# A change to a kernel

A Trainium2 kernel in Tile for eight cores. Each change is traced through the code before it is run; then its result is given, and at the end why.

## The inputs

From the reference program:

~~~python
D_MODEL = 1024
BATCH = 1
SEQ = 256
DEPTH = 2
N_MIXERS = 2
N_SSM_LAYERS = (DEPTH + 1) // 2
N_ATTN_LAYERS = DEPTH // 2
SSM_WIDTH = D_MODEL
SSM_GROUP = 16
SSM_GROUPS = SSM_WIDTH // SSM_GROUP
SSM_STATE = 64
DT_MIN = 1e-3
DT_MAX = 1e-1
HEAD_DIM = 128
N_HEADS = D_MODEL // HEAD_DIM
ATTN_WIDTH = N_HEADS * HEAD_DIM
ROT_DIM = HEAD_DIM // 4
ROPE_THETA = 500000.0
MOBA_BLOCK = 256
MOBA_TOPK = 3
Q_CHUNK = 128
NORM_EPS = 1e-6
kernel_name = "hybrid_s5_moba_interleaved"
~~~

The reference program's inputs, by name, type and shape, before any split over the cores:

~~~text
x: bfloat16 [1, 256, 1024]
norm_g: bfloat16 [2, 1024]
ssm_w_in: bfloat16 [1, 1024, 2048]
ssm_a_re: bfloat16 [1, 64, 64]
ssm_a_im: bfloat16 [1, 64, 64]
ssm_log_dt: bfloat16 [1, 64]
ssm_b_re: bfloat16 [1, 64, 64, 16]
ssm_b_im: bfloat16 [1, 64, 64, 16]
ssm_c_re: bfloat16 [1, 64, 16, 64]
ssm_c_im: bfloat16 [1, 64, 16, 64]
ssm_d: bfloat16 [1, 1024]
ssm_w_glu: bfloat16 [1, 1024, 1024]
ssm_b_glu: bfloat16 [1, 1024]
ssm_w_out: bfloat16 [1, 1024, 1024]
attn_w_in: bfloat16 [1, 1024, 4096]
attn_q_gain: bfloat16 [1, 128]
attn_k_gain: bfloat16 [1, 128]
attn_w_out: bfloat16 [1, 1024, 1024]
~~~

## The kernel

This version passes the check below.

~~~python
import math
from concourse import mybir
import concourse.bass as bass
A = mybir.AluOpType
AF = mybir.ActivationFunctionType
F32 = mybir.dt.float32
BF = mybir.dt.bfloat16
HF = mybir.dt.float16
I32 = mybir.dt.int32
X = mybir.AxisListType.X
EPS = 1e-6
MAGIC = 12582912.0
TWO_PI = 6.2831845
T = 4
NCH = 256 // T
HC = NCH // 2
NP = T + 1
def input_shard_spec():
    S = ("core_a", "core_b", "hbm")
    return {
        "x": (None, None, S),
        "norm_g": (None, S),
        "ssm_a_re": (None, S, None),
        "ssm_a_im": (None, S, None),
        "ssm_log_dt": (None, S),
        "ssm_b_re": (None, S, None, None),
        "ssm_b_im": (None, S, None, None),
        "ssm_c_re": (None, S, None, None),
        "ssm_c_im": (None, S, None, None),
        "ssm_d": (None, S),
        "ssm_w_glu": (None, None, S),
        "ssm_b_glu": (None, S),
        "ssm_w_out": (None, None, S),
        "attn_w_out": (None, None, S),
    }
def bc(ap, axis, shape):
    return ap.unsqueeze(axis).broadcast_to(shape)
def kernel(tc, ins, outs):
    nc = tc.nc
    V, S, G, PE, SY = nc.vector, nc.scalar, nc.gpsimd, nc.tensor, nc.sync
    out = outs[0]
    D = mybir.DependencyInfo(mybir.DependencyClass.Sync, mybir.DependencyReason.DATA)
    with tc.sbuf_pool(name="sb", bufs=1) as sb, tc.psum_pool(name="ps", bufs=1) as pp:
        def st(name, shape, dt=F32):
            return sb.tile(shape, dt, name=name)
        def pt(name, shape, tag, dt=F32):
            return pp.tile(shape, dt, name=name, tag="b%d" % tag)
        def ex(name, dt=HF):
            return [st(name + str(b), [128, 8, 128], dt) for b in range(2)]
        x_all, y_all, y2_all, h_all, o_all, f_all = ex("x_all"), ex("y_all"), ex("y2_all"), ex("h_all"), ex("o_all"), ex("f_all", BF)
        ssx_all = st("ssx_all", [128, 8, 2])
        ssh_all = [st("ssh_all%d" % b, [128, 8, 1]) for b in range(2)]
        shared = [t[:] for t in x_all + y_all + y2_all + h_all + o_all + f_all + ssh_all] + [ssx_all[:]]
        with tc.manual_schedule(), tc.collective(replica_groups=[list(range(8))], sems=15, shared_outs=shared) as cc:
            seq = [0]
            def gather(dst, src, repeat="R p f -> S p R f", sizes=None):
                n = seq[0]
                seq[0] += 1
                cc.remote_dma_broadcast_einops(dst, src, remote_sem=cc.sems[n], repeat=repeat, sizes=sizes)
                trig = cc.last_trigger
                cc.wait_inc(cc.sems[n], 16, acquire=[dst])
                return trig
            def gather_rows(dst, src):
                return gather(dst, src, "R (q k) f -> S (R q) k f", {"k": 8})
            def after(ins_, trg):
                tc.add_manual_dep(ins_.ins, trg.ins.name, D, reason="after send")
            def groups4(name):
                return ins[name][0].rearrange("(i g) p -> (g p) i", g=2)
            ldt, mk = st("ldt", [1, 8], BF), st("mk", [1, 2, 128], BF)
            x_nat = st("x_nat", [128, 2, 128], BF)
            ng = st("ng", [128, 2], BF)
            lib, lrb = st("lib", [128, 4], BF), st("lrb", [128, 4], BF)
            Bn = [st("Bn%d" % r, [128, 4, 16], BF) for r in range(2)]
            def load_b(eng, r):
                eng.dma_start(out=Bn[r][:], in_=ins["ssm_b_im" if r else "ssm_b_re"][0].rearrange("(i g) p c -> (g p) i c", g=2))
            S.preload_act_table_set("exp_and_others")
            SY.dma_start(out=lrb[:], in_=groups4("ssm_a_re"))
            S.dma_start(out=x_nat[:], in_=ins["x"][0].rearrange("(b p) n -> p b n", p=128))
            S.dma_start(out=lib[:], in_=groups4("ssm_a_im"))
            S.dma_start(out=ldt[:], in_=ins["ssm_log_dt"][:, :])
            S.dma_start(out=ng[:], in_=ins["norm_g"].rearrange("l p -> p l"))
            pid = SY.partition_id()
            w_u, w_z = ([st("w_%s%d" % (n, j), [128, 4, 128], BF) for j in range(2)] for n in "uz")
            wsrc = ins["ssm_w_in"][0].rearrange("(p k) (h n) -> p h k n", p=128, h=2)
            def load_win(t, h, j):
                return SY.dma_start(out=t[j][:], in_=wsrc[:, h, 4 * j:4 * j + 4, bass.ds(pid * 128, 128)])
            Cn = [st("Cn%d" % r, [128, 64], BF) for r in range(2)]
            for j in range(2):
                load_win(w_u, 0, j)
            load_b(SY, 1)
            load_b(SY, 0)
            db, bg = st("db", [128, 1], BF), st("bg", [128, 1], BF)
            SY.dma_start(out=db[:], in_=ins["ssm_d"].rearrange("l p -> p l"))
            SY.dma_start(out=bg[:], in_=ins["ssm_b_glu"].rearrange("l p -> p l"))
            wrm = st("wrm", [128, 512], BF)
            V.memset(wrm[:], 0.0)
            ident, idh = st("ident", [128, 128], BF), st("idh", [128, 128], HF)
            V.memset(ident[:], 1.0)
            rfi, pos, pcol = st("rfi", [128, 16]), st("pos", [128, 2]), st("pcol", [128, 2], I32)
            cst, rf = st("cst", [128, 16]), st("rf", [128, 16])
            V.memset(cst[:, 9:10], -math.log(2 * math.pi))
            V.memset(mk[:], 0.0)
            for g in range(2):
                V.memset(mk[:, g, 64 * g:64 * g + 64], 1.0)
            kmp, kmr = st("kmp", [128, NP]), st("kmr", [128, NCH])
            G.affine_select(out=ident[:], in_=ident[:], compare_op=A.is_equal, fill=0.0, base=0,
                            pattern=[[-1, 128]], channel_multiplier=1)
            G.iota(rfi[:], pattern=[[1, 16]], base=0, channel_multiplier=0, allow_small_or_imprecise_dtypes=True)
            G.iota(pos[:], pattern=[[128, 2]], base=0, channel_multiplier=1, allow_small_or_imprecise_dtypes=True)
            G.iota(kmp[:], pattern=[[1, NP]], base=0, channel_multiplier=0, allow_small_or_imprecise_dtypes=True)
            G.iota(kmr[:], pattern=[[T, NCH]], base=0, channel_multiplier=0, allow_small_or_imprecise_dtypes=True)
            G.iota(pcol[:, 0:1], pattern=[[0, 1]], base=0, channel_multiplier=1)
            for r, n in ((0, "ssm_c_re"), (1, "ssm_c_im")):
                G.dma_start(out=Cn[r][:], in_=ins[n][0].rearrange("g c p -> (g c) p"))
            S.activation(rf[:], rfi[:], AF.Exp, scale=-math.log(500000.0) / 16.0, bias=cst[:, 9:10])
            ra, rt = st("ra", [128, 2, 2, 16]), st("rt", [128, 2, 16])
            for b in range(2):
                G.tensor_scalar(ra[:, 1, b], rf[:], pos[:, b:b + 1], None, op0=A.mult)
            G.tensor_scalar(rt[:], ra[:, 1], MAGIC, MAGIC, op0=A.add, op1=A.subtract)
            G.tensor_tensor(ra[:, 1], ra[:, 1], rt[:], op=A.subtract)
            V.memset(cst[:, 0:4], math.e)
            V.memset(cst[:, 4:8], -0.5)
            V.memset(cst[:, 8:9], math.pi / 2)
            V.memset(cst[:, 10:11], EPS / 2)
            V.tensor_copy(idh[:], ident[:])
            W = [st("W%d" % r, [128, T, 4, 2, 16], BF) for r in range(2)]
            tb = [st("tb%d" % b, [128, 2, 128], HF) for b in range(2)]
            cmask = st("cmask", [128, 128], BF)
            Vt = st("Vt", [128, NP, 2, 4, 2, 16], BF)
            Kl = st("Kl", [128, T, 32], BF)
            MT = st("MT", [128, 2, 4, NCH])
            Sb = st("Sb", [128, 2, 4, NCH + 2], BF)
            mag = st("mag", [128, NP, 4])
            for r in range(2):
                V.memset(W[r][:], 0.0)
            V.memset(mag[:, 0], 1.0)
            def warm(t, n):
                for _ in range(n):
                    PE.matmul(t[:], wrm[:, 0:128], wrm[:], start=True, stop=True)
            def bank(name, tag, n):
                t = pt(name, [128, 512], tag)
                warm(t, n)
                return t[:, 0:128]
            V.memset(Sb[:, :, :, 0:2], 0.0)
            V.memset(Vt[:], 0.0)
            dt_, lrdt, phi, t0, t1, den, rden, ivr, ivi = (st("sm%d" % j, [128, 4])[:] for j in range(9))
            u_ps = [pt("u_ps%d" % b, [128, 512], 4 + b) for b in range(2)]
            warm(u_ps[0], 5)
            xt_ps = pt("xt_ps", [128, 2, 128], 0, BF)
            dt_ps = pt("dt_ps", [128, 4], 1)
            xg = [st("xg%d" % b, [128, 128], HF) for b in range(2)]
            ssx = st("ssx", [128, 2])
            scr, scr2 = st("scr", [128, 128], BF), st("scr2", [128, 128], BF)
            for b in range(2):
                PE.transpose(xt_ps[:, b], x_nat[:, b], ident[:])
            for g in range(2):
                PE.matmul(dt_ps[:], mk[:, g], ldt[:].rearrange("o (i g) -> o g i", g=2)[:, g], start=(g == 0), stop=(g == 1))
            S.activation(dt_, dt_ps[:], AF.Exp)
            S.preload_act_table_set("trig_and_small")
            for b in range(2):
                V.scalar_tensor_tensor(scr2[:], x_nat[:, b], 1.0, x_nat[:, b], op0=A.mult, op1=A.mult, accum_out=ssx[:, b:b + 1])
            trig = gather(ssx_all[:], ssx[:])
            rs0, rs0b, pmask = st("rs0", [128, 4]), st("rs0b", [128, 2]), st("pmask", [128, 2])
            V.tensor_scalar(phi, lib[:], 1.0 / (2 * math.pi), None, op0=A.mult)
            V.tensor_tensor(den, lrb[:], lrb[:], op=A.mult)
            V.tensor_tensor(lrdt, lrb[:], dt_, op=A.mult)
            V.tensor_tensor(phi, phi, dt_, op=A.mult)
            V.tensor_tensor(t1, lib[:], lib[:], op=A.mult)
            V.tensor_scalar(t0, phi, MAGIC, MAGIC, op0=A.add, op1=A.subtract)
            V.tensor_tensor(den, den, t1, op=A.add)
            V.tensor_tensor(phi, phi, t0, op=A.subtract)
            V.reciprocal(rden, den)
            G.tensor_tensor(mag[:, 1], cst[:, 0:4], lrdt, op=A.pow)
            angp, angpt = st("angp", [128, 2, NP, 4]), st("angpt", [128, NP, 4])
            angr, angrt = st("angr", [128, 2, 4, NCH]), st("angrt", [128, 4, NCH])
            abp = st("abp", [128, 2, NP, 4])
            rotb = st("rotb", [128, 2, 4, NCH], BF)
            rcs = st("rcs", [128, 2, 2, 16])
            V.tensor_tensor(angp[:, 1], bc(phi, 1, [128, NP, 4]), bc(kmp[:], 2, [128, NP, 4]), op=A.mult)
            V.tensor_tensor(ivr, lrb[:], rden, op=A.mult)
            V.tensor_scalar(angpt[:], angp[:, 1], MAGIC, MAGIC, op0=A.add, op1=A.subtract)
            V.tensor_tensor(ivi, lib[:], rden, op=A.mult)
            V.tensor_tensor(angp[:, 1], angp[:, 1], angpt[:], op=A.subtract)
            V.tensor_scalar(xg[0][:], xt_ps[:, 0], ng[:, 0:1], None, op0=A.mult)
            V.tensor_tensor(mag[:, 2], mag[:, 1], mag[:, 1], op=A.mult)
            V.tensor_scalar(xg[1][:], xt_ps[:, 1], ng[:, 0:1], None, op0=A.mult)
            V.tensor_tensor(mag[:, 3:5], mag[:, 1:3], bc(mag[:, 2], 1, [128, 2, 4]), op=A.mult)
            V.tensor_reduce(rs0[:, 0:2], ssx_all[:].rearrange("p r b -> p b r"), axis=X, op=A.add)
            V.tensor_scalar(rs0b[:], rs0[:, 0:2], 1.0 / 1024, EPS, op0=A.mult, op1=A.add)
            gather_rows(x_all[0][:], xg[0][:])
            gather_rows(x_all[1][:], xg[1][:])
            ngf = st("ngf", [128, 1])
            G.tensor_copy(ngf[:], ng[:, 1:2])
            for j in range(2):
                after(load_win(w_z, 1, j), trig)
            w_glu, w_out, w_ao = (st(n, [128, 8, 128], BF) for n in ("w_glu", "w_out", "w_ao"))
            w_at = [st("w_at%d" % q, [128, 8, 2, 128], BF) for q in range(2)]
            asrc = ins["attn_w_in"][0].rearrange("(p k) (q n) -> p q k n", p=128, q=4)
            def load_wat(q, k0=0, k1=8):
                return SY.dma_start(out=w_at[q // 2][:, k0:k1, q % 2], in_=asrc[:, q, k0:k1, bass.ds(pid * 128, 128)])
            SY.dma_start(out=w_glu[:], in_=ins["ssm_w_glu"][0].rearrange("(p k) n -> p k n", p=128))
            gb = st("gb", [128, 2, 128], BF)
            SY.dma_start(out=gb[:, 0], in_=ins["attn_q_gain"][:, :].broadcast_to([128, 128]))
            SY.dma_start(out=gb[:, 1], in_=ins["attn_k_gain"][:, :].broadcast_to([128, 128]))
            SY.dma_start(out=w_out[:], in_=ins["ssm_w_out"][0].rearrange("(p k) n -> p k n", p=128))
            load_wat(0)
            load_wat(1)
            load_wat(2)
            def sincos(dst, ang):
                S.activation(ang[:, 0], ang[:, 1], AF.Abs)
                S.activation(dst[:, 1], ang[:, 1], AF.Sin, scale=TWO_PI)
                S.activation(dst[:, 0], ang[:, 0], AF.Sin, scale=-TWO_PI, bias=cst[:, 8:9])
            sincos(abp, angp)
            mgr, mgi = st("mgr", [128, NP, 4]), st("mgi", [128, NP, 4])
            f1, f2, sF = (st(n, [128, 2, NP, 4]) for n in ("f1", "f2", "sF"))
            Fk = [st("Fk%d" % r, [128, T, 4], BF) for r in range(2)]
            shF = [128, 2, NP, 4]
            G.tensor_tensor(rs0[:, 2:4], rs0b[:], cst[:, 4:6], op=A.pow)
            G.tensor_tensor(angr[:, 1], bc(phi, 2, [128, 4, NCH]), bc(kmr[:], 1, [128, 4, NCH]), op=A.mult)
            V.tensor_tensor(mgr[:], mag[:], bc(ivr, 1, [128, NP, 4]), op=A.mult)
            V.tensor_tensor(mgi[:], mag[:], bc(ivi, 1, [128, NP, 4]), op=A.mult)
            V.tensor_scalar(pcol[:, 1:2], pcol[:, 0:1], 4, 1, op0=A.logical_shift_right, op1=A.bitwise_and)
            V.tensor_tensor(f1[:], abp[:], bc(mgr[:], 1, shF), op=A.mult)
            V.tensor_tensor(f2[:], abp[:], bc(mgi[:], 1, shF), op=A.mult)
            V.tensor_copy(pmask[:, 1:2], pcol[:, 1:2])
            V.tensor_tensor(sF[:, 0], f1[:, 0], f2[:, 1], op=A.add)
            V.tensor_tensor(sF[:, 1], f1[:, 1], f2[:, 0], op=A.subtract)
            V.tensor_scalar(pmask[:, 0:1], pmask[:, 1:2], -1.0, 1.0, op0=A.mult, op1=A.add)
            for r in range(2):
                V.tensor_tensor(Fk[r][:], sF[:, r, 1:], sF[:, r, 0:T], op=A.subtract)
            shW = [128, T, 4, 16]
            wt = [st("wt%d" % j, shW, BF) for j in range(4)]
            Bb = [bc(Bn[r][:], 1, shW) for r in range(2)]
            Fb = [bc(Fk[r][:], 3, shW) for r in range(2)]
            def wcomb(r, op):
                for g in range(2):
                    P0 = slice(64 * g, 64 * g + 64)
                    V.tensor_tensor(W[r][P0, :, :, g], wt[2 * r][P0], wt[2 * r + 1][P0], op=op)
            G.tensor_tensor(wt[2][:], Bb[1], Fb[0], op=A.mult)
            G.tensor_tensor(wt[3][:], Bb[0], Fb[1], op=A.mult)
            V.tensor_tensor(wt[0][:], Bb[0], Fb[0], op=A.mult)
            V.tensor_tensor(wt[1][:], Bb[1], Fb[1], op=A.mult)
            V.tensor_scalar(angrt[:], angr[:, 1], MAGIC, MAGIC, op0=A.add, op1=A.subtract)
            wcomb(0, A.subtract)
            V.tensor_tensor(abp[:], abp[:], bc(mag[:], 1, [128, 2, NP, 4]), op=A.mult)
            wcomb(1, A.add)
            G.tensor_tensor(angr[:, 1], angr[:, 1], angrt[:], op=A.subtract)
            u_n = [st("u_n%d" % b, [128, 128], HF) for b in range(2)]
            uT = st("uT", [128, NCH, T], HF)
            W_ps = [pt("W_ps%d" % r, [128, T, 128], 2 + r, BF) for r in range(2)]
            Wt = [st("Wt%d" % r, [128, T, 128], BF) for r in range(2)]
            uT_ps = [pt("uT_ps%d" % b, [128, 128], 1 if b else 7, HF) for b in range(2)]
            def proj(b):
                for k in range(8):
                    PE.matmul(u_ps[b][:, 0:128], x_all[b][:, k], w_u[k // 4][:, k % 4], start=(k == 0), stop=(k == 7))
            def unorm(b):
                S.activation(u_n[b][:], u_ps[b][:, 0:128], AF.Copy, scale=rs0[:, 2 + b:3 + b])
            def utrans(b):
                PE.transpose(uT_ps[b][:], u_n[b][:], idh[:])
            def ucopy(b):
                S.copy(uT[:, HC * b:HC * b + HC].rearrange("p j t -> p (j t)"), uT_ps[b][:])
            def wtrans(r):
                for k in range(T):
                    PE.transpose(W_ps[r][:, k], W[r][:, k].rearrange("p i g c -> p (i g c)"), ident[:])
            Cm = [st("Cm%d" % r, [128, 2, 64], BF) for r in range(2)]
            C_ps = pt("C_ps", [128, 2, 4, 2, 16], 6, BF)
            Cc = [st("Cc%d" % r, [128, 4, 16], BF) for r in range(3)]
            xg2 = st("xg2", [128, 2, 128])
            def cmask2(r):
                for g in range(2):
                    S.activation(Cm[r][:, g], Cn[r][:], AF.Copy, scale=pmask[:, g:g + 1])
            cmask2(0)
            warm(u_ps[0], 9)
            proj(0)
            unorm(0)
            cmask2(1)
            proj(1)
            unorm(1)
            for r in range(2):
                PE.transpose(C_ps[:, r].rearrange("p i g c -> p (i g c)"), Cm[r][:].rearrange("p g q -> p (g q)"), ident[:])
            utrans(0)
            wtrans(0)
            utrans(1)
            wtrans(1)
            warm(u_ps[0], 2)
            for r in range(2):
                for g in range(2):
                    P0 = slice(64 * g, 64 * g + 64)
                    S.copy(Cc[r][P0], C_ps[P0, r, :, g])
            for g in range(2):
                P0 = slice(64 * g, 64 * g + 64)
                S.activation(Cc[2][P0], C_ps[P0, 0, :, g], AF.Copy, scale=-1.0)
            ucopy(0)
            ucopy(1)
            sincos(rotb, angr)
            V.tensor_copy(Wt[0][:], W_ps[0][:])
            V.tensor_copy(Wt[1][:], W_ps[1][:])
            shV = [128, NP, 4, 16]
            vt = [st("vt%d" % j, shV, BF) for j in range(4)]
            Ab = [bc(abp[:, r], 3, shV) for r in range(2)]
            Cb = [bc(Cc[r][:], 1, shV) for r in range(3)]
            V.tensor_tensor(vt[0][:], Cb[0], Ab[0], op=A.mult)
            V.tensor_tensor(vt[1][:], Cb[1], Ab[1], op=A.mult)
            dbf, dd, hb, zh = st("dbf", [128, 1]), st("dd", [128, 128], BF), st("hb", [128, 1]), st("zh", [128, 2])
            G.tensor_tensor(vt[2][:], Cb[1], Ab[0], op=A.mult)
            G.tensor_tensor(vt[3][:], Cb[2], Ab[1], op=A.mult)
            G.tensor_copy(dbf[:], db[:])
            for r in (1, 0):
                for g in range(2):
                    P0 = slice(64 * g, 64 * g + 64)
                    G.tensor_tensor(Vt[P0, :, r, :, g], vt[3 if r else 0][P0], vt[2 if r else 1][P0], op=A.subtract)
            G.tensor_scalar(zh[:], rs0[:, 2:4], 0.5, None, op0=A.mult)
            G.tensor_scalar(hb[:], bg[:], 0.5, None, op0=A.mult)
            Xp = [pt("Xp%d" % i, [128, 2, NCH], (6, 4, 5, 2)[i]) for i in range(4)]
            for r in range(2):
                for t in range(T):
                    for i in range(4):
                        R = slice(32 * i, 32 * i + 32)
                        PE.matmul(Xp[i][:, r], Wt[r][R, T - 1 - t], uT[R, :, t], start=(t == 0), stop=(t == T - 1),
                                  tile_position=(32 * i, 0))
            Pt = [st("Pt%d" % r, [128, 4, NCH], BF) for r in range(2)]
            r1, r2 = st("r1", [128, 2, 4, NCH], BF), st("r2", [128, 2, 4, NCH], BF)
            Xs = [st("Xs%d" % i, [128, 2, NCH], BF) for i in range(3)]
            for i in range(3):
                S.copy(Xs[i][:], Xp[i][:])
            for i in (3, 0, 1, 2):
                src = Xp[i] if i == 3 else Xs[i]
                V.tensor_tensor(r1[:, :, i], src[:], bc(rotb[:, 0, i], 1, [128, 2, NCH]), op=A.mult)
                V.tensor_tensor(r2[:, :, i], src[:], bc(rotb[:, 1, i], 1, [128, 2, NCH]), op=A.mult)
            S.activation(xg2[:], xt_ps[:], AF.Copy, scale=ngf[:])
            S.copy(MT[:], mag[:, T].unsqueeze(1).unsqueeze(3).broadcast_to([128, 2, 4, NCH]))
            V.tensor_tensor(Pt[0][:], r1[:, 0], r2[:, 1], op=A.add)
            V.tensor_tensor(Pt[1][:], r1[:, 1], r2[:, 0], op=A.subtract)
            V.memset(MT[:, :, :, 0:1], 0.0)
            Rs = [st("Rs%d" % r, [128, 4, NCH], BF) for r in range(2)]
            for r in range(2):
                V.tensor_tensor_scan(Rs[r][:].rearrange("p i j -> p (i j)"), MT[:, r].rearrange("p i j -> p (i j)"),
                                     Pt[r][:].rearrange("p i j -> p (i j)"), initial=0.0, op0=A.mult, op1=A.add)
            q1, q2 = st("q1", [128, 2, 4, NCH], BF), st("q2", [128, 2, 4, NCH], BF)
            for r in range(2):
                V.tensor_tensor(q1[:, r], Rs[r][:], rotb[:, 0], op=A.mult)
                V.tensor_tensor(q2[:, r], Rs[r][:], rotb[:, 1], op=A.mult)
            V.tensor_tensor(Sb[:, 0, :, 2:], q1[:, 0], q2[:, 1], op=A.subtract)
            V.tensor_tensor(Sb[:, 1, :, 2:], q1[:, 1], q2[:, 0], op=A.add)
            z_ps = [pt("z_ps%d" % b, [128, 128], 7 if b else 1) for b in range(2)]
            zt, sz = ([st(n + str(b), [128, 128], d) for b in range(2)] for n, d in (("zt", F32), ("sz", HF)))
            for b in range(2):
                for k in range(8):
                    PE.matmul(z_ps[b][:], x_all[b][:, k], w_z[k // 4][:, k % 4], start=(k == 0), stop=(k == 7))
            sincos(rcs, ra)
            S.preload_act_table_set("gelu_apprx_tanh_and_others")
            S.activation(dd[:], ident[:], AF.Copy, scale=dbf[:])
            for b in range(2):
                G.memset(tb[b][:], 0.0)
            G.memset(cmask[:], 0.0)
            G.affine_select(out=cmask[:], in_=cmask[:], compare_op=A.is_ge, fill=-1e30, base=0,
                            pattern=[[-1, 128]], channel_multiplier=1)
            ctab, stab = st("ctab", [128, 2, 2, 128]), st("stab", [128, 2, 2, 2, 16])
            for b in range(2):
                for h in range(2):
                    shp = [128, 2, 16]
                    G.tensor_tensor(ctab[:, b, :, 16 * h:16 * h + 16], gb[:, :, 16 * h:16 * h + 16], bc(rcs[:, 0, b], 1, shp), op=A.mult)
                    G.tensor_tensor(stab[:, b, :, h], gb[:, :, 16 - 16 * h:32 - 16 * h], bc(rcs[:, 1, b], 1, shp), op=A.mult)
            G.tensor_scalar(stab[:, :, :, 0], stab[:, :, :, 0], -1.0, None, op0=A.mult)
            for b in range(2):
                G.tensor_copy(ctab[:, b, :, 32:], gb[:, :, 32:])
            y_ps = [bank("y_ps%d" % b, 3 + b, (1 - b) * 5).rearrange("p (j t) -> p j t", t=T) for b in range(2)]
            K_ps = pt("K_ps", [128, T, 32], 6)
            for i in range(4):
                R = slice(32 * i, 32 * i + 32)
                for r in range(2):
                    PE.matmul(K_ps[R], W[r][:, 0, i].rearrange("p g c -> p (g c)"),
                              Vt[:, 0:T, r, i].rearrange("p k g c -> p k (g c)"),
                              start=(r == 0), stop=(r == 1), tile_position=(0, 32 * i))
            S.copy(Kl[:], K_ps[:])
            for b in range(2):
                S.activation(zt[b][:], z_ps[b][:], AF.Tanh, scale=zh[:, b:b + 1])
            yT = [st("yT%d" % b, [128, 128], HF) for b in range(2)]
            for b in range(2):
                J = slice(HC * b, HC * b + HC)
                PE.matmul(y_ps[b][:], dd[:], uT[:, J], start=True, stop=False)
                for k in range(T):
                    for i in range(4):
                        R = slice(32 * i, 32 * i + 32)
                        PE.matmul(y_ps[b][R, :, k:T], Kl[R, k], uT[R, J, 0:T - k], start=False, stop=False,
                                  tile_position=(32 * i, 32 * i))
            for b in range(2):
                for t in range(T):
                    for r in range(2):
                        for i in range(4):
                            R = slice(32 * i, 32 * i + 32)
                            PE.matmul(y_ps[b][R, :, t], Vt[:, t + 1, r, i].rearrange("p g c -> p (g c)"),
                                      Sb[:, r, i, 1 + HC * b:1 + HC * b + HC],
                                      start=False, stop=(r == 1 and t == T - 1), tile_position=(0, 32 * i))
            for b in range(2):
                act = S.activation(yT[b][:], y_ps[b][:].rearrange("p j t -> p (j t)"), AF.Gelu_apprx_tanh)
                gather_rows(y_all[b][:], yT[b][:])
            after(load_wat(3, 0, 4), act)
            sT_ps = pt("sT_ps", [128, 2, 128], 2, HF)
            szT = st("szT", [128, 2, 128], HF)
            wz = [st("wz%d" % b, [128, 128]) for b in range(2)]
            for b in range(2):
                V.tensor_scalar(zt[b][:], zt[b][:], 1.0, rs0[:, 2 + b:3 + b], op0=A.add, op1=A.mult)
                V.tensor_tensor(sz[b][:], z_ps[b][:], zt[b][:], op=A.mult)
                PE.transpose(sT_ps[:, b], sz[b][:], idh[:])
            S.activation(szT[:], sT_ps[:], AF.Copy, scale=0.25)
            for b in range(2):
                V.tensor_tensor(wz[b][:], yT[b][:], szT[:, b], op=A.mult)
            g_ps = [bank("g_ps%d" % b, 5 * b, (1 - b) * 5) for b in range(2)]
            th, y2 = ([st(n + str(b), [128, 128], d) for b in range(2)] for n, d in (("th", F32), ("y2", HF)))
            for b in range(2):
                for k in range(8):
                    PE.matmul(g_ps[b][:], w_glu[:, k], y_all[b][:, k], start=(k == 0), stop=(k == 7))
                act = S.activation(th[b][:], g_ps[b][:], AF.Tanh, scale=0.5, bias=hb[:])
                V.scalar_tensor_tensor(y2[b][:], th[b][:], 1.0, wz[b][:], op0=A.add, op1=A.mult)
                gather_rows(y2_all[b][:], y2[b][:])
            after(load_wat(3, 4, 8), act)
            S.preload_act_table_set("exp_and_others")
            h_ps = [bank("h_ps%d" % b, 6 - 4 * b, (1 - b) * 5) for b in range(2)]
            hn_ps = [pt("hn_ps%d" % b, [128, 128], 3 + b) for b in range(2)]
            hg = [st("hg%d" % b, [128, 128], HF) for b in range(2)]
            h_nat = [st("h_nat%d" % b, [128, 128]) for b in range(2)]
            ssh = [st("ssh%d" % b, [128, 1]) for b in range(2)]
            def hT(b):
                for k in range(8):
                    PE.matmul(h_ps[b][:], w_out[:, k], y2_all[b][:, k], start=(k == 0), stop=(k == 7))
                V.scalar_tensor_tensor(hg[b][:], h_ps[b][:], ng[:, 1:2], xg2[:, b], op0=A.mult, op1=A.add)
                gather_rows(h_all[b][:], hg[b][:])
            def hN(b):
                for k in range(8):
                    PE.matmul(hn_ps[b][:], y2_all[b][:, k], w_out[:, k], start=(k == 0), stop=(k == 7))
            def hS(b):
                V.tensor_tensor(h_nat[b][:], hn_ps[b][:], x_nat[:, b], op=A.add)
                S.activation(scr[:], h_nat[b][:], AF.Square, accum_out=ssh[b][:])
                gather(ssh_all[b][:], ssh[b][:])
            hT(0)
            hN(0)
            hS(0)
            hT(1)
            hN(1)
            hS(1)
            def two(name, shape, dt=F32):
                return [st(name + str(b), shape, dt) for b in range(2)]
            k_ps = [pt("k_ps%d" % b, [128, 128], (1, 0)[b]) for b in range(2)]
            q_ps = [pt("q_ps%d" % b, [128, 128], (7, 5)[b]) for b in range(2)]
            vz_ps = [[None, None], [None, None]]
            mx, nm, lsum, rl, rv = (two(n, [128, 1]) for n in ("mx", "nm", "lsum", "rl", "rv"))
            pin, pw = st("pin", [128, 6]), st("pw", [128, 6])
            def col(t, j):
                return t[:, j:j + 1]
            rq, rk, hf = ([col(pw, j) for j in js] for js in ((2, 4), (0, 3), (1, 5)))
            m4 = [col(pin, 1), col(pin, 5)]
            ss = st("ss", [128, 6])
            ms = two("ms", [128, 8])
            sqs = [two("sqs%d" % b, [128, 128], BF) for b in range(2)]
            raw, dg = two("raw", [128, 2, 128], HF), two("dg", [128, 128], HF)
            qkT = two("qkT", [128, 2, 128], HF)
            vn, zt2, zu2, sz2 = two("vn", [128, 128], HF), two("zt2", [128, 128]), two("zu2", [128, 128]), two("sz2", [128, 128], HF)
            p = two("p", [128, 256], HF)
            szT2 = two("szT2", [128, 128], HF)
            pT = two("pT", [128, 2, 128], HF)
            oz = two("oz", [128, 128], HF)
            fin = two("fin", [128, 128], BF)
            s_ps = [None, None]
            def mmk(b):
                for k in range(8):
                    PE.matmul(k_ps[b][:], h_all[b][:, k], w_at[0][:, k, 1], start=(k == 0), stop=(k == 7))
            def mmq(b):
                for k in range(8):
                    PE.matmul(q_ps[b][:], h_all[b][:, k], w_at[0][:, k, 0], start=(k == 0), stop=(k == 7))
            def mmv(b, j):
                for k in range(8):
                    PE.matmul(vz_ps[b][j][:], h_all[b][:, k], w_at[1][:, k, j], start=(k == 0), stop=(k == 7))
            def stats(b):
                S.activation(ms[b][:], ssh_all[b][:, :, 0], AF.Identity, scale=1.0 / 256, bias=cst[:, 10:11], accum_out=m4[b])
            def square(b, j):
                c = (2, 4)[b] if j == 0 else (0, 3)[b]
                return S.activation(sqs[b][j][:], (k_ps if j else q_ps)[b][:], AF.Square, accum_out=col(ss, c))
            def norm(b, j):
                c = (2, 4)[b] if j == 0 else (0, 3)[b]
                V.scalar_tensor_tensor(col(pin, c), m4[b], 32 * EPS, col(ss, c), op0=A.mult, op1=A.add)
            def powers(j):
                G.tensor_tensor(pw[:, j:j + 2], pin[:, j:j + 2], cst[:, 4:6], op=A.pow)
            def rope(b, j):
                src = (k_ps if j else q_ps)[b]
                V.tensor_tensor(raw[b][:, j], src[:], ctab[:, b, j], op=A.mult)
                V.tensor_tensor(tb[b][:, j, 0:32].rearrange("p (h e) -> p h e", h=2), src[:, 0:32].rearrange("p (h e) -> p h e", h=2)[:, ::-1], stab[:, b, j], op=A.mult)
            def kdiag(b):
                V.tensor_scalar(dg[b][:], idh[:], rk[b], 128.0 ** 0.5, op0=A.mult, op1=A.mult)
            def trans(b, j):
                t = pt("t_ps%d%d" % (b, j), [128, 128], 3 + j)
                m = dg[b] if j else idh
                PE.matmul(t[:], raw[b][:, j], m[:], start=True, stop=False)
                PE.matmul(t[:], tb[b][:, j], m[:], start=False, stop=True)
                if b and j:
                    V.tensor_copy(qkT[b][:, j], t[:])
                else:
                    S.copy(qkT[b][:, j], t[:])
            def vgate(b):
                S.activation(vn[b][:], vz_ps[b][0][:], AF.Copy, scale=rv[b][:])
            def rvs(b):
                G.tensor_scalar(rv[b][:], hf[b], 2.0, None, op0=A.mult)
            def zgate(b):
                S.activation(zt2[b][:], vz_ps[b][1][:], AF.Tanh, scale=hf[b])
                G.tensor_scalar(zu2[b][:], zt2[b][:], 1.0, hf[b], op0=A.add, op1=A.mult)
            def recl(b):
                V.reciprocal(rl[b][:], lsum[b][:])
            def ztrans(b):
                V.scalar_tensor_tensor(sz2[b][:], zu2[b][:], rl[b][:], vz_ps[b][1][:], op0=A.mult, op1=A.mult)
            def ztrans2(b):
                zT_ps[b] = pt("zT_ps%d" % b, [128, 128], (6, 2)[b], HF)
                PE.transpose(zT_ps[b][:], sz2[b][:], idh[:])
                S.copy(szT2[b][:], zT_ps[b][:])
            def scores(b):
                n = 128 * (b + 1)
                s_ps[b] = pt("s_ps%d" % b, [128, 256], 1 - b)
                PE.matmul(s_ps[b][:, n - 128:n], ident[:], cmask[:], start=True, stop=False)
                PE.matmul(s_ps[b][:, n - 128:n], qkT[b][:, 0], qkT[b][:, 1], start=False, stop=True)
                if b:
                    PE.matmul(s_ps[b][:, 0:128], qkT[b][:, 0], qkT[0][:, 1], start=True, stop=True)
            def rowmax(b):
                n = 128 * (b + 1)
                V.tensor_reduce(mx[b][:], s_ps[b][:, 0:n], axis=X, op=A.max)
            def rownm(b):
                V.tensor_scalar(nm[b][:], mx[b][:], rq[b], -1.0, op0=A.mult, op1=A.mult)
            def expo(b):
                n = 128 * (b + 1)
                S.activation(p[b][:, 0:n], s_ps[b][:, 0:n], AF.Exp, scale=rq[b], bias=nm[b][:], accum_out=lsum[b][:])
            def soft(b):
                pT_ps = pt("pT_ps%d" % b, [128, 2, 128], 3 + b, HF)
                for kb in range(b + 1):
                    PE.transpose(pT_ps[:, kb], p[b][:, 128 * kb:128 * kb + 128], idh[:])
                if b:
                    S.copy(pT[b][:], pT_ps[:])
                else:
                    V.tensor_copy(pT[b][:, 0:1], pT_ps[:, 0:1])
            o_ps, zT_ps = [None, None], [None, None]
            def outbank(b, n):
                o_ps[b] = bank("o_ps%d" % b, (7, 5)[b], n)
            def outmm(b):
                for kb in range(b + 1):
                    PE.matmul(o_ps[b][:], vn[kb][:], pT[b][:, kb], start=(kb == 0), stop=(kb == b))
            def outgate(b):
                V.tensor_tensor(oz[b][:], o_ps[b][:], szT2[b][:], op=A.mult)
                gather_rows(o_all[b][:], oz[b][:])
            mmk(0)
            stats(0)
            square(0, 1)
            mmq(0)
            norm(0, 1)
            powers(0)
            rope(0, 1)
            square(0, 0)
            mmk(1)
            norm(0, 0)
            stats(1)
            act = square(1, 1)
            after(SY.dma_start(out=w_ao[:], in_=ins["attn_w_out"][0].rearrange("(p k) n -> p k n", p=128)), act)
            mmq(1)
            rope(0, 0)
            norm(1, 1)
            powers(2)
            square(1, 0)
            kdiag(0)
            rope(1, 1)
            norm(1, 0)
            rvs(0)
            powers(4)
            vz_ps[0][1] = pt("z_ps20", [128, 128], 6)
            mmv(0, 1)
            trans(0, 0)
            trans(0, 1)
            rope(1, 0)
            kdiag(1)
            vz_ps[1][1] = pt("z_ps21", [128, 128], 2)
            mmv(1, 1)
            scores(0)
            zgate(0)
            trans(1, 0)
            rowmax(0)
            trans(1, 1)
            rownm(0)
            vz_ps[0][0] = pt("v_ps20", [128, 128], 7)
            mmv(0, 0)
            rvs(1)
            zgate(1)
            expo(0)
            scores(1)
            vz_ps[1][0] = pt("v_ps21", [128, 128], 5)
            mmv(1, 0)
            vgate(0)
            rowmax(1)
            recl(0)
            rownm(1)
            vgate(1)
            expo(1)
            ztrans(0)
            soft(0)
            outbank(0, 3)
            ztrans2(0)
            outmm(0)
            soft(1)
            recl(1)
            ztrans(1)
            outgate(0)
            outbank(1, 2)
            ztrans2(1)
            outmm(1)
            outgate(1)
            for b in range(2):
                f_ps = bank("f_ps%d" % b, 1 - b, (3, 1)[b])
                for k in range(8):
                    PE.matmul(f_ps[:], o_all[b][:, k], w_ao[:, k], start=(k == 0), stop=(k == 7))
                V.tensor_tensor(fin[b][:], f_ps[:], h_nat[b][:], op=A.add)
                gather(f_all[b][:], fin[b][:])
                SY.dma_start(out=out[0, 128 * b:128 * b + 128, :], in_=f_all[b][:].rearrange("p r n -> p (r n)"))
~~~

## The check

Each version is built for the chip and then run in the instruction-level simulator with its race detector on. The run must end, and the outputs must be finite and agree with the reference within bounds. A version can fail by a data race, a semaphore race, a deadlock, NaN or inf, wrong values, a read of memory that it has not written, or a refusal by the build. The simulator fills memory that was never written with NaN and refuses most reads of bytes that still belong to an earlier tile. Tile gives a tile its slot at its first write; tiles of one tag take their slots in the order in which the code first writes them, while other ready work may be reordered; a deadlock over slots is found when the kernel is built. The race detector takes semaphore waits and drains, with what follows from them, as order. Queue order serves between TensorE's matmuls and transposes, except in the row-tile case below; on another engine it does not order a compute instruction's write after an earlier compute instruction's read, whatever the distance. It also counts as data races, when nothing orders them, two engines on one PSUM bank and 32-partition quadrant, reads included; two matmuls from different row tiles of one tiling mode into one bank and quadrant; and two Pool instructions in which different Q7 cores both read or both write the same 16 partitions, the cores being counted from each operand's start partition. A wait on an engine's compute instruction covers its earlier compute instructions. Most reads of SBUF or PSUM bytes last written under another tensor's name are refused, padding included.

## Change 1, to the kernel above

~~~diff
--- before.py
+++ after.py
@@ -126,10 +126,10 @@
             W = [st("W%d" % r, [128, T, 4, 2, 16], BF) for r in range(2)]
             tb = [st("tb%d" % b, [128, 2, 128], HF) for b in range(2)]
             cmask = st("cmask", [128, 128], BF)
-            Vt = st("Vt", [128, NP, 2, 4, 2, 16], BF)
+            Vt = st("Vt", [128, T, 2, 4, 2, 16], BF)
             Kl = st("Kl", [128, T, 32], BF)
             MT = st("MT", [128, 2, 4, NCH])
-            Sb = st("Sb", [128, 2, 4, NCH + 2], BF)
+            Q = [st("Q%d" % j, [128, 2, 4, NCH + 2], BF) for j in range(2)]
             mag = st("mag", [128, NP, 4])
             for r in range(2):
                 V.memset(W[r][:], 0.0)
@@ -141,7 +141,8 @@
                 t = pt(name, [128, 512], tag)
                 warm(t, n)
                 return t[:, 0:128]
-            V.memset(Sb[:, :, :, 0:2], 0.0)
+            for j in range(2):
+                V.memset(Q[j][:, :, :, 0:2], 0.0)
             V.memset(Vt[:], 0.0)
             dt_, lrdt, phi, t0, t1, den, rden, ivr, ivi = (st("sm%d" % j, [128, 4])[:] for j in range(9))
             u_ps = [pt("u_ps%d" % b, [128, 512], 4 + b) for b in range(2)]
@@ -174,7 +175,7 @@
             angp, angpt = st("angp", [128, 2, NP, 4]), st("angpt", [128, NP, 4])
             angr, angrt = st("angr", [128, 2, 4, NCH]), st("angrt", [128, 4, NCH])
             abp = st("abp", [128, 2, NP, 4])
-            rotb = st("rotb", [128, 2, 4, NCH], BF)
+            rotb = st("rotb", [128, 3, 4, NCH], BF)
             rcs = st("rcs", [128, 2, 2, 16])
             V.tensor_tensor(angp[:, 1], bc(phi, 1, [128, NP, 4]), bc(kmp[:], 2, [128, NP, 4]), op=A.mult)
             V.tensor_tensor(ivr, lrb[:], rden, op=A.mult)
@@ -211,6 +212,8 @@
                 S.activation(dst[:, 1], ang[:, 1], AF.Sin, scale=TWO_PI)
                 S.activation(dst[:, 0], ang[:, 0], AF.Sin, scale=-TWO_PI, bias=cst[:, 8:9])
             sincos(abp, angp)
+            xg2 = st("xg2", [128, 2, 128])
+            S.activation(xg2[:], xt_ps[:], AF.Copy, scale=ngf[:])
             mgr, mgi = st("mgr", [128, NP, 4]), st("mgi", [128, NP, 4])
             f1, f2, sF = (st(n, [128, 2, NP, 4]) for n in ("f1", "f2", "sF"))
             Fk = [st("Fk%d" % r, [128, T, 4], BF) for r in range(2)]
@@ -265,7 +268,6 @@
             Cm = [st("Cm%d" % r, [128, 2, 64], BF) for r in range(2)]
             C_ps = pt("C_ps", [128, 2, 4, 2, 16], 6, BF)
             Cc = [st("Cc%d" % r, [128, 4, 16], BF) for r in range(3)]
-            xg2 = st("xg2", [128, 2, 128])
             def cmask2(r):
                 for g in range(2):
                     S.activation(Cm[r][:, g], Cn[r][:], AF.Copy, scale=pmask[:, g:g + 1])
@@ -295,9 +297,9 @@
             sincos(rotb, angr)
             V.tensor_copy(Wt[0][:], W_ps[0][:])
             V.tensor_copy(Wt[1][:], W_ps[1][:])
-            shV = [128, NP, 4, 16]
+            shV = [128, T, 4, 16]
             vt = [st("vt%d" % j, shV, BF) for j in range(4)]
-            Ab = [bc(abp[:, r], 3, shV) for r in range(2)]
+            Ab = [bc(abp[:, r, 1:], 3, shV) for r in range(2)]
             Cb = [bc(Cc[r][:], 1, shV) for r in range(3)]
             V.tensor_tensor(vt[0][:], Cb[0], Ab[0], op=A.mult)
             V.tensor_tensor(vt[1][:], Cb[1], Ab[1], op=A.mult)
@@ -311,7 +313,7 @@
                     G.tensor_tensor(Vt[P0, :, r, :, g], vt[3 if r else 0][P0], vt[2 if r else 1][P0], op=A.subtract)
             G.tensor_scalar(zh[:], rs0[:, 2:4], 0.5, None, op0=A.mult)
             G.tensor_scalar(hb[:], bg[:], 0.5, None, op0=A.mult)
-            Xp = [pt("Xp%d" % i, [128, 2, NCH], (6, 4, 5, 2)[i]) for i in range(4)]
+            Xp = [pt("Xp%d" % i, [128, 2, NCH], (0, 4, 5, 2)[i]) for i in range(4)]
             for r in range(2):
                 for t in range(T):
                     for i in range(4):
@@ -327,7 +329,10 @@
                 src = Xp[i] if i == 3 else Xs[i]
                 V.tensor_tensor(r1[:, :, i], src[:], bc(rotb[:, 0, i], 1, [128, 2, NCH]), op=A.mult)
                 V.tensor_tensor(r2[:, :, i], src[:], bc(rotb[:, 1, i], 1, [128, 2, NCH]), op=A.mult)
-            S.activation(xg2[:], xt_ps[:], AF.Copy, scale=ngf[:])
+            C0 = st("C0", [128, 2, 4, 2, 16], BF)
+            S.copy(C0[:, 0], C_ps[:, 0])
+            S.activation(C0[:, 1], C_ps[:, 1], AF.Copy, scale=-1.0)
+            S.activation(rotb[:, 2], angr[:, 1], AF.Sin, scale=-TWO_PI)
             S.copy(MT[:], mag[:, T].unsqueeze(1).unsqueeze(3).broadcast_to([128, 2, 4, NCH]))
             V.tensor_tensor(Pt[0][:], r1[:, 0], r2[:, 1], op=A.add)
             V.tensor_tensor(Pt[1][:], r1[:, 1], r2[:, 0], op=A.subtract)
@@ -336,43 +341,30 @@
             for r in range(2):
                 V.tensor_tensor_scan(Rs[r][:].rearrange("p i j -> p (i j)"), MT[:, r].rearrange("p i j -> p (i j)"),
                                      Pt[r][:].rearrange("p i j -> p (i j)"), initial=0.0, op0=A.mult, op1=A.add)
-            q1, q2 = st("q1", [128, 2, 4, NCH], BF), st("q2", [128, 2, 4, NCH], BF)
-            for r in range(2):
-                V.tensor_tensor(q1[:, r], Rs[r][:], rotb[:, 0], op=A.mult)
-                V.tensor_tensor(q2[:, r], Rs[r][:], rotb[:, 1], op=A.mult)
-            V.tensor_tensor(Sb[:, 0, :, 2:], q1[:, 0], q2[:, 1], op=A.subtract)
-            V.tensor_tensor(Sb[:, 1, :, 2:], q1[:, 1], q2[:, 0], op=A.add)
+                V.tensor_tensor(Q[0][:, r, :, 2:], Rs[r][:], rotb[:, 0], op=A.mult)
+                V.tensor_tensor(Q[1][:, r, :, 2:], Rs[r][:], rotb[:, 1 + r], op=A.mult)
             z_ps = [pt("z_ps%d" % b, [128, 128], 7 if b else 1) for b in range(2)]
             zt, sz = ([st(n + str(b), [128, 128], d) for b in range(2)] for n, d in (("zt", F32), ("sz", HF)))
             for b in range(2):
                 for k in range(8):
                     PE.matmul(z_ps[b][:], x_all[b][:, k], w_z[k // 4][:, k % 4], start=(k == 0), stop=(k == 7))
+            K_ps = pt("K_ps", [128, T, 32], 6)
+            for i in range(4):
+                R = slice(32 * i, 32 * i + 32)
+                for k in range(T):
+                    for r in range(2):
+                        PE.matmul(K_ps[R, k], W[r][:, k, i].rearrange("p g c -> p (g c)"), C0[:, r, i].rearrange("p g c -> p (g c)"),
+                                  start=(r == 0), stop=(r == 1), tile_position=(0, 32 * i))
+            S.activation(dd[:], ident[:], AF.Copy, scale=dbf[:])
             sincos(rcs, ra)
+            S.copy(Kl[:], K_ps[:])
             S.preload_act_table_set("gelu_apprx_tanh_and_others")
-            S.activation(dd[:], ident[:], AF.Copy, scale=dbf[:])
             for b in range(2):
                 G.memset(tb[b][:], 0.0)
             G.memset(cmask[:], 0.0)
             G.affine_select(out=cmask[:], in_=cmask[:], compare_op=A.is_ge, fill=-1e30, base=0,
                             pattern=[[-1, 128]], channel_multiplier=1)
-            ctab, stab = st("ctab", [128, 2, 2, 128]), st("stab", [128, 2, 2, 2, 16])
-            for b in range(2):
-                for h in range(2):
-                    shp = [128, 2, 16]
-                    G.tensor_tensor(ctab[:, b, :, 16 * h:16 * h + 16], gb[:, :, 16 * h:16 * h + 16], bc(rcs[:, 0, b], 1, shp), op=A.mult)
-                    G.tensor_tensor(stab[:, b, :, h], gb[:, :, 16 - 16 * h:32 - 16 * h], bc(rcs[:, 1, b], 1, shp), op=A.mult)
-            G.tensor_scalar(stab[:, :, :, 0], stab[:, :, :, 0], -1.0, None, op0=A.mult)
-            for b in range(2):
-                G.tensor_copy(ctab[:, b, :, 32:], gb[:, :, 32:])
             y_ps = [bank("y_ps%d" % b, 3 + b, (1 - b) * 5).rearrange("p (j t) -> p j t", t=T) for b in range(2)]
-            K_ps = pt("K_ps", [128, T, 32], 6)
-            for i in range(4):
-                R = slice(32 * i, 32 * i + 32)
-                for r in range(2):
-                    PE.matmul(K_ps[R], W[r][:, 0, i].rearrange("p g c -> p (g c)"),
-                              Vt[:, 0:T, r, i].rearrange("p k g c -> p k (g c)"),
-                              start=(r == 0), stop=(r == 1), tile_position=(0, 32 * i))
-            S.copy(Kl[:], K_ps[:])
             for b in range(2):
                 S.activation(zt[b][:], z_ps[b][:], AF.Tanh, scale=zh[:, b:b + 1])
             yT = [st("yT%d" % b, [128, 128], HF) for b in range(2)]
@@ -384,18 +376,27 @@
                         R = slice(32 * i, 32 * i + 32)
                         PE.matmul(y_ps[b][R, :, k:T], Kl[R, k], uT[R, J, 0:T - k], start=False, stop=False,
                                   tile_position=(32 * i, 32 * i))
-            for b in range(2):
-                for t in range(T):
-                    for r in range(2):
+            for n, (r, q) in enumerate(((0, Q[0][:, 0]), (1, Q[1][:, 0]), (1, Q[0][:, 1]), (0, Q[1][:, 1]))):
+                for b in range(2):
+                    for t in range(T):
                         for i in range(4):
                             R = slice(32 * i, 32 * i + 32)
-                            PE.matmul(y_ps[b][R, :, t], Vt[:, t + 1, r, i].rearrange("p g c -> p (g c)"),
-                                      Sb[:, r, i, 1 + HC * b:1 + HC * b + HC],
-                                      start=False, stop=(r == 1 and t == T - 1), tile_position=(0, 32 * i))
+                            PE.matmul(y_ps[b][R, :, t], Vt[:, t, r, i].rearrange("p g c -> p (g c)"),
+                                      q[:, i, 1 + HC * b:1 + HC * b + HC],
+                                      start=False, stop=(n == 3 and t == T - 1), tile_position=(0, 32 * i))
             for b in range(2):
                 act = S.activation(yT[b][:], y_ps[b][:].rearrange("p j t -> p (j t)"), AF.Gelu_apprx_tanh)
                 gather_rows(y_all[b][:], yT[b][:])
             after(load_wat(3, 0, 4), act)
+            ctab, stab = st("ctab", [128, 2, 2, 128]), st("stab", [128, 2, 2, 2, 16])
+            for b in range(2):
+                for h in range(2):
+                    shp = [128, 2, 16]
+                    G.tensor_tensor(ctab[:, b, :, 16 * h:16 * h + 16], gb[:, :, 16 * h:16 * h + 16], bc(rcs[:, 0, b], 1, shp), op=A.mult)
+                    G.tensor_tensor(stab[:, b, :, h], gb[:, :, 16 - 16 * h:32 - 16 * h], bc(rcs[:, 1, b], 1, shp), op=A.mult)
+            G.tensor_scalar(stab[:, :, :, 0], stab[:, :, :, 0], -1.0, None, op0=A.mult)
+            for b in range(2):
+                G.tensor_copy(ctab[:, b, :, 32:], gb[:, :, 32:])
             sT_ps = pt("sT_ps", [128, 2, 128], 2, HF)
             szT = st("szT", [128, 2, 128], HF)
             wz = [st("wz%d" % b, [128, 128]) for b in range(2)]
~~~

### Trace

1. Hunks in order.
- `Vt` shrinks from NP=5 to T=4 powers. `Sb` is replaced by `Q[0]`, `Q[1]`, each `[128,2,4,66]`, with columns 0:2 zeroed by V.
- `rotb` grows to three planes.
- `xg2` (tile and S read of `xt_ps`) moves up to just after `sincos(abp, angp)`.
- `vt` uses T powers; `Ab` takes `abp[:, r, 1:]`.
- `Xp[0]` moves from tag 6 to tag 0.
- S gains two writes of `C0` from `C_ps` and a Sin into `rotb[:, 2]`.
- `q1`, `q2` and the `Sb` combination go; V writes products straight into `Q`.
- `K_ps` moves after the `z_ps` matmuls and uses `W[r][:, k, i]` with `C0`. `dd` and the `Kl` copy move; the `ctab`/`stab` block moves below the y gathers.
- The y state matmuls become four (r, q) passes.

2. Powers. `Ab[r]` is `abp[:, r, 1:]`, shape [128,4,4], broadcast to [128,4,4,16], which equals `shV`. `Vt[:, t]` now holds power t+1 for t=0..3. The old read was `Vt[:, t + 1]` and the new one is `Vt[:, t]`, so t=0 takes power 1 and t=3 takes power 4. No read of index 4 remains.

3. Is the power-0 plane, formerly used by `K_ps`, replaced correctly? Old `Vt[:,0,0]` is Cre and `Vt[:,0,1]` is `vt[3]-vt[2]` at power 0, namely -Cim. New `C0[:,0]` copies `C_ps[:,0]` and `C0[:,1]` scales `C_ps[:,1]` by -1, so the signs agree.

4. Block structure: `Vt` was zero off the diagonal, whereas `C0` copies all of `C_ps`. `Cm[r][:, g]` is `Cn` times `pmask[:, g]`, and pmask selects the parity of the group (p>>4)&1. After the transpose, row half g is nonzero only in columns of that same g. `C0` is therefore block-masked already.

5. Is `W[k]` with power 0 of C the same as `W[0]` with power k? `Fk[k] = sF[k+1]-sF[k]`, and sF is A^k/lambda (real part cos·ivr+sin·ivi, imaginary part sin·ivr−cos·ivi). So `W[k]` is A^k·`W[0]`, and Re(C·W_k) is Cre·Wre − Cim·Wim. The kernel K_k is unchanged up to bf16 rounding.

6. Accumulation in `K_ps`. For i=0: k=0 r=0 starts (clears bits of bank 6, quadrant 0), r=1 adds and stops; k=1 starts again on columns 32..63. The Trainium skill's PSUM page states that `first_mm` clears bits over bank × quadrant and leaves data. Each k group is finished before the next starts, through k=3 and i=3, so nothing is lost. Every quadrant and all 128 columns are written before `S.copy(Kl[:], K_ps[:])`. The four i's share row tile 0, as `tile_position=(0, 32 * i)` shows.

7. State sum. Required: V0·(R0cos−R1sin)+V1·(R1cos+R0sin). `Q[0][:, r]` is R_r·cos; `Q[1][:, 0]` is R0·sin; `Q[1][:, 1]` uses `rotb[:, 2]`, −sin. The four passes (0,Q0·0), (1,Q1·0), (1,Q0·1), (0,Q1·1) give V0R0cos, V1R0sin, V1R1cos, −V0R1sin. All terms match.

8. Indices: b=0 reads columns 1..32, b=1 reads 33..64 of 66. Column 1 is zeroed by the memset; columns 2..65 come from the V products. For both r and both j the bytes are written. `start=False` in all passes rests on the `dd` matmul with `start=True` across the four quadrants; the stop is at n=3, t=3.

9. Sin: |`angr[:,1]`| ≤ 0.5 after rounding, so the argument stays in about ±3.1415923, the same range as before. The trig table was preloaded and used by `sincos(rotb, angr)`; the intervening S instructions are copies. `sincos(rcs, ra)` follows before the gelu preload.

10. `xg2` moved: do S and V now read bank 0 together? V reads `xt_ps` in `xg[0]` and `xg[1]`; S formerly read far later, but now only `sincos(abp)` and `ngf` stand before it, and `sincos(abp)` does not cover `xg[1]`. Two engines reading one bank would count as a conflict. Both accesses are of one PSUM tile, though, and Tile's bank tracker serializes any same-bank pair of two engines within a tensor. The V reads come first in the code, so S waits for them. V's `xg[1]` depends on `ng` and the transposes, not on this S instruction: no cycle. `ngf` is written by G earlier in the code.

11. `Xp[0]` on tag 0: the previous tile `xt_ps` has readers V `xg` and S `xg2`, all coded before the first Xp matmul. With the old placement of `xg2` this would have deadlocked, since S read `xt_ps` after `Xs` copied Xp; the move removes that cycle. The four row tiles write banks 0, 4, 5, 2, all distinct. The next tag-0 tile is `g_ps0`, much later, after `Xs[0]`.

12. Bank 6: `C_ps` is read by S for `Cc` and `C0`, then released; `K_ps` follows. S reaches `C0` after the `Xs` copies, which wait only for earlier PE work. PE reaches `K_ps` after `z_ps`. `Kl` then waits for PE, and what PE's K matmuls need of S, `C0` included, stands before it. `dd` waits for `dbf`, a G copy behind `vt[3]`; those need `Cc`, written earlier on S. No loop forms.

13. V's `Q[1]` product waits for `rotb[:, 2]`, whose S predecessors are the `Xs` and `C0` copies; `MT` follows without waiting on the scan.

14. `ctab`/`stab` on G now follow the y gathers and precede `rope`, their first reader. `rcs` and `gb` are written before. Operands are SBUF with full partitions, so Q7 cores keep their own partitions. The internals of the gather calls are left aside here; their count and order are unchanged.

15. Space: `Vt` −512 bytes, states +1056, `rotb` +512, `C0` +512, `q1`/`q2` −2048, each `vt` −128. The sum falls. No use of `Sb`, `q1` or `q2` is left.

16. Weighing: no fault was followed to a failure. The riskiest new access is S's early read of `xt_ps` beside V's; Tile's serialization within one tile closes it, and the algebra, banks and waits all agree. The forecast is that the version passes.

Verdict before the run: it passes the check (chance of passing: 88 in 100).

### Result

The version passed the check.

## Why change 1 passed

A near version deadlocked:

~~~text
concourse.bass_interp.DeadlockException: Deadlock detected!
Tile Xp0_419 (needed by I-423, InstMatmult from kernel.py::320) is waiting for a slot of tag 'b6' of pool 'ps' (bufs=1); all of that tag's slots are held by C_ps_337.
If the tiles on a line above must be live at the same time, raise bufs= for their tag or give some of them another tag.
Core 0, ins I-424, InstMatmult from kernel.py::320 deadlocked waiting for instruction I-423, InstMatmult from kernel.py::320 to start in instruction I-424
Core 0, ins I-425, InstMatmult from kernel.py::320 deadlocked waiting for instruction I-424, InstMatmult from kernel.py::320 to start in instruction I-425
[cut]
~~~

From that version to this one:

~~~diff
--- before.py
+++ after.py
@@ -213,4 +213,6 @@
                 S.activation(dst[:, 0], ang[:, 0], AF.Sin, scale=-TWO_PI, bias=cst[:, 8:9])
             sincos(abp, angp)
+            xg2 = st("xg2", [128, 2, 128])
+            S.activation(xg2[:], xt_ps[:], AF.Copy, scale=ngf[:])
             mgr, mgi = st("mgr", [128, NP, 4]), st("mgi", [128, NP, 4])
             f1, f2, sF = (st(n, [128, 2, NP, 4]) for n in ("f1", "f2", "sF"))
@@ -267,5 +269,4 @@
             C_ps = pt("C_ps", [128, 2, 4, 2, 16], 6, BF)
             Cc = [st("Cc%d" % r, [128, 4, 16], BF) for r in range(3)]
-            xg2 = st("xg2", [128, 2, 128])
             def cmask2(r):
                 for g in range(2):
@@ -313,5 +314,5 @@
             G.tensor_scalar(zh[:], rs0[:, 2:4], 0.5, None, op0=A.mult)
             G.tensor_scalar(hb[:], bg[:], 0.5, None, op0=A.mult)
-            Xp = [pt("Xp%d" % i, [128, 2, NCH], (6, 4, 5, 2)[i]) for i in range(4)]
+            Xp = [pt("Xp%d" % i, [128, 2, NCH], (0, 4, 5, 2)[i]) for i in range(4)]
             for r in range(2):
                 for t in range(T):
@@ -348,5 +349,5 @@
                 for k in range(8):
                     PE.matmul(z_ps[b][:], x_all[b][:, k], w_z[k // 4][:, k % 4], start=(k == 0), stop=(k == 7))
-            K_ps = pt("K_ps", [128, T, 32], 0)
+            K_ps = pt("K_ps", [128, T, 32], 6)
             for i in range(4):
                 R = slice(32 * i, 32 * i + 32)
@@ -367,5 +368,4 @@
             for b in range(2):
                 S.activation(zt[b][:], z_ps[b][:], AF.Tanh, scale=zh[:, b:b + 1])
-            S.activation(xg2[:], xt_ps[:], AF.Copy, scale=ngf[:])
             yT = [st("yT%d" % b, [128, 128], HF) for b in range(2)]
             for b in range(2):
~~~

The change keeps `C_ps` live longer. `S.copy(C0[:, 0], C_ps[:, 0])` and the scaled copy after it sit on the Scalar queue behind the `Xs` copies.

The near version put `Xp0` on tag 6, the bank of `C_ps`. `Xp0`'s first matmul needed that slot, the slot needed the `C0` copies, and those queue behind `S.copy(Xs[i][:], Xp[i][:])`, which needs `Xp0`. The message names `Xp0_419` waiting for tag `b6`, held by `C_ps_337`; the Scalar half is read from the code. The rule is that a one-buffer tag frees only after the earlier tile's last access, read or write, here the `C0` copies. By the check, a deadlock over slots is found when the kernel is built, so no output of that version was ever compared.

Here `(0, 4, 5, 2)[i]` sends `Xp0` to tag 0, and the early `S.activation(xg2[:], xt_ps[:], ...)` ends the last read of `xt_ps` before any `Xs` copy. `K_ps` takes tag 6 after the `C0` copies. With `xg2` where the near version had it, behind the `Xs` and `Kl` copies on the Scalar queue, `Xp0` or `K_ps` on tag 0 would meet a like cycle (read from the code, not run alone). In the kernel before the change, `Xp0` also used tag 6, but the last reads of `C_ps` were the `Cc` copies, ahead of the `Xs` copies.

On a chip. No chip run of this version is shown, and a pass in the simulator leaves that open.

The trace in hindsight. The forecast was right. Steps 11 and 12 decided it: step 11 closes tag 0 by the early `xg2` and sees the cycle its old place would make, and step 12 orders `C_ps`, the `C0` copies and `K_ps` on tag 6. The trace did not spell out that leaving `Xp0` on tag 6 would deadlock, which is the near version's reported fault. Step 14 left the gather internals aside. The pass settles, for the simulator, the doubt about bank 0 in step 10 and the slot and queue loops weighed in steps 11 to 13.

To carry over. When a change adds a late read of a PSUM tile, take the next tile of that one-buffer tag and check whether its first write is needed by any instruction queued ahead of that read on the reading engine.
